# A change to a kernel

A Trainium2 kernel in Tile for eight cores. Each change is traced through the code before it is run; then its result is given, and at the end why.

## The inputs

From the reference program:

~~~python
D_MODEL = 1024
BATCH = 1
SEQ = 1024
DEPTH = 1
CHUNK = 64
Q_BLOCK = 128
ATT_WIDTH = D_MODEL // 2
N_DIFF_HEADS = 4
DIFF_HEAD_DIM = ATT_WIDTH // (2 * N_DIFF_HEADS)
GMLP_WIDTH = D_MODEL - ATT_WIDTH
N_GMLP_GROUPS = 4
GMLP_GROUP_DIM = GMLP_WIDTH // N_GMLP_GROUPS
GMLP_CHUNK = 128
IN_WIDTH = 3 * ATT_WIDTH + 2 * GMLP_WIDTH
D_FF = 2816
CONV_WIDTH = 3
ROPE_THETA = 10000.0
LN_EPS = 1e-5
DEEPNORM_ALPHA = (2 * DEPTH) ** 0.25
DEEPNORM_BETA = (8 * DEPTH) ** -0.25
kernel_name = "hybrid_diffattn_gmlp_convffn_deepnorm"
_first_inputs = setup_float32
_narrow_inputs = setup_float32
~~~

The reference program's inputs, by name, type and shape, before any split over the cores:

~~~text
x: bfloat16 [1, 1024, 1024]
w_in: bfloat16 [1, 1024, 2560]
lambda_q1: bfloat16 [1, 64]
lambda_k1: bfloat16 [1, 64]
lambda_q2: bfloat16 [1, 64]
lambda_k2: bfloat16 [1, 64]
subln_g: bfloat16 [1, 128]
gmlp_ln_g: bfloat16 [1, 512]
gmlp_ln_b: bfloat16 [1, 512]
w_spatial: bfloat16 [1, 4, 128, 128]
b_spatial: bfloat16 [1, 4, 128]
w_out: bfloat16 [1, 1024, 1024]
ln1_g: bfloat16 [1, 1024]
ln1_b: bfloat16 [1, 1024]
w_gate: bfloat16 [1, 1024, 2816]
w_up: bfloat16 [1, 1024, 2816]
conv_w: bfloat16 [1, 3, 2816]
conv_b: bfloat16 [1, 2816]
w_down: bfloat16 [1, 2816, 1024]
ln2_g: bfloat16 [1, 1024]
ln2_b: bfloat16 [1, 1024]
~~~

## The kernel

This version passes the check below.

~~~python
import math
import numpy as np
import ml_dtypes
import concourse.bass as bass
from concourse import mybir
F32 = mybir.dt.float32
BF = mybir.dt.bfloat16
ACT = mybir.ActivationFunctionType
ALU = mybir.AluOpType
AX = mybir.AxisListType
ALPHA = 2.0 ** 0.25
LAMBDA_INIT = 0.8 - 0.6 * math.exp(-0.3 * 0)
EPS = 1e-5
ALL8 = ("core_a", "core_b", "hbm")
GROUPS = [list(range(8))]
NEG = -1e30
def input_shard_spec():
    return {
        "w_gate": (None, None, ALL8),
        "w_up": (None, None, ALL8),
        "conv_w": (None, None, ALL8),
        "conv_b": (None, ALL8),
    }
def _bf(a):
    return np.ascontiguousarray(np.asarray(a, dtype=np.float32).astype(ml_dtypes.bfloat16))
def _tables():
    pos = np.arange(1024, dtype=np.float64)
    inv = 1.0 / (10000.0 ** (np.arange(0, 64, 2, dtype=np.float64) / 64))
    ang = pos[None, :] * inv[:, None]
    cos = np.tile(np.cos(ang), (4, 1)).reshape(128, 2, 512)
    sin = np.tile(np.sin(ang), (4, 1)).reshape(128, 2, 512)
    trig = np.stack([cos, sin], axis=2)
    ident = np.eye(128)
    rot = np.zeros((64, 64))
    for j in range(32):
        rot[j + 32, j] = -1.0
        rot[j, j + 32] = 1.0
    sc = np.ones((1, 128))
    sc[0, :64] = 0.125
    big_r = np.zeros((128, 128))
    big_r[:64, :64] = rot
    big_r[64:, 64:] = rot
    tri = np.triu(np.ones((128, 128)))
    mats = np.stack([ident, ident * sc, big_r * sc, tri], axis=1)
    return _bf(trig), _bf(mats)
def kernel(tc, ins, outs):
    nc = tc.nc
    out = outs[0]
    trig_np, mats_np = _tables()
    trig_d = nc.inline_tensor(trig_np, name="trig_const")
    mats_d = nc.inline_tensor(mats_np, name="mats_const")
    E = mybir.EngineType
    x = ins["x"][0]
    w_in = ins["w_in"][0]
    pid = nc.sync.partition_id()
    head = pid // 2
    def after(later, earlier, sync=True):
        tc.add_manual_dep(later.ins, earlier.ins.name, mybir.DependencyInfo(
            mybir.DependencyClass.Sync if sync else mybir.DependencyClass.NoSync, mybir.DependencyReason.DATA), reason="order")
    with tc.sbuf_pool(name="sb", bufs=1) as pool, tc.sbuf_pool(name="wk", bufs=2) as work, \
            tc.psum_pool(name="pa", bufs=2) as pa, tc.psum_pool(name="pb", bufs=4) as pb, \
            tc.manual_schedule(engines={E.PE, E.Activation, E.DVE, E.SP, E.Pool}):
        def bank(name, dt=F32, shape=None):
            return pb.tile(shape or [128, 512], dt, name=name, tag="B")
        def wide(name):
            return pa.tile([128, 1024], F32, name=name, tag="A")
        mats = pool.tile([128, 4, 128], BF, name="mats")
        nc.scalar.dma_start(out=mats[:], in_=mats_d[:, :, :])
        nc.scalar.preload_act_table_set("gelu_and_others")
        ident = mats[:, 0, :]
        x_row = pool.tile([128, 8, 1024], BF, name="x_row", tag="big1")
        w_qk = pool.tile([128, 8, 128], BF, name="w_qk")
        w_v = pool.tile([128, 8, 128], BF, name="w_v")
        trig = pool.tile([128, 2, 2, 512], BF, name="trig")
        x_own = pool.tile([128, 1024], BF, name="x_own")
        def load_x(a):
            nc.sync.dma_start(out=x_row[:, a, :], in_=x[128 * a:128 * a + 128, :])
        for a in range(4):
            load_x(a)
        nc.sync.dma_start(out=w_qk[:, :, 0:64], in_=w_in[:, bass.ds(pid * 64, 64)].rearrange("(k p) c -> p k c", p=128))
        nc.sync.dma_start(out=w_qk[:, :, 64:128], in_=w_in[:, bass.ds(pid * 64 + 512, 64)].rearrange("(k p) c -> p k c", p=128))
        nc.sync.dma_start(out=trig[:, 0], in_=trig_d[:, 0])
        for a in range(4, 8):
            load_x(a)
        nc.sync.dma_start(out=w_v[:], in_=w_in[:, bass.ds(head * 128 + 1024, 128)].rearrange("(k p) c -> p k c", p=128))
        nc.sync.dma_start(out=trig[:, 1], in_=trig_d[:, 1])
        nc.sync.dma_start(out=x_own[:], in_=x[bass.ds(pid * 128, 128), :])
        w_zb = pool.tile([128, 8, 1024], BF, name="w_zb", tag="w_zb")
        w_sp = pool.tile([128, 4, 128], BF, name="w_sp")
        bs_bc = pool.tile([128, 512], BF, name="bs_bc")
        for h in (1, 0):
            nc.sync.dma_start(out=w_zb[:, :, h * 512:h * 512 + 512],
                              in_=w_in[:, 1536 + h * 512:2048 + h * 512].rearrange("(k p) c -> p k c", p=128))
            if h == 1:
                nc.sync.dma_start(out=w_sp[:], in_=ins["w_spatial"][0].rearrange("g t s -> t g s"))
                nc.sync.dma_start(out=bs_bc[:], in_=ins["b_spatial"].rearrange("o g t -> o (g t)").broadcast_to([128, 512]))
        w_o = pool.tile([128, 8, 1024], BF, name="w_o", tag="big1")
        for h in (1, 0):
            nc.sync.dma_start(out=w_o[:, 4 * h:4 * h + 4, :],
                              in_=ins["w_out"][0, 512 * h:512 * h + 512, :].rearrange("(k p) c -> p k c", p=128))
        w_g = pool.tile([128, 8, 352], BF, name="w_g")
        w_u = pool.tile([128, 8, 352], BF, name="w_u")
        zero = pool.tile([128, 512], BF, name="zero")
        nc.vector.memset(zero[:], 0.0)
        vec = pool.tile([37, 128], BF, name="vec")
        nc.vector.memset(vec[:], 0.0)
        lamv = pool.tile([128, 4, 64], BF, name="lamv")
        for i, n in enumerate(["lambda_q1", "lambda_k1", "lambda_q2", "lambda_k2"]):
            nc.gpsimd.dma_start(out=lamv[:, i, :], in_=ins[n][0:1, :].broadcast_to([128, 64]))
        nc.gpsimd.dma_start(out=vec[17:21, :], in_=ins["gmlp_ln_g"][0].rearrange("(k p) -> k p", p=128))
        nc.gpsimd.dma_start(out=vec[21:25, :], in_=ins["gmlp_ln_b"][0].rearrange("(k p) -> k p", p=128))
        nc.gpsimd.dma_start(out=vec[16:17, :], in_=ins["subln_g"][0:1, :])
        nc.gpsimd.dma_start(out=vec[0:8, :], in_=ins["ln1_g"][0].rearrange("(k p) -> k p", p=128))
        nc.gpsimd.dma_start(out=vec[8:16, :], in_=ins["ln1_b"][0].rearrange("(k p) -> k p", p=128))
        CB = 25
        for ft, n in ((0, 128), (1, 128), (2, 96)):
            nc.gpsimd.dma_start(out=vec[CB + 3 * ft:CB + 3 + 3 * ft, 0:n], in_=ins["conv_w"][0, :, ft * 128:ft * 128 + n])
        nc.gpsimd.dma_start(out=vec[CB + 9:CB + 11, :], in_=ins["conv_b"][0, 0:256].rearrange("(t f) -> t f", f=128))
        nc.gpsimd.dma_start(out=vec[CB + 11:CB + 12, 0:96], in_=ins["conv_b"][0:1, 256:352])
        qk_aug = pool.tile([128, 2, 1024], BF, name="qk_aug")
        nc.vector.memset(qk_aug[64:97, :, :], 0.0)
        nc.vector.memset(qk_aug[64:65, 1, :], 1.0)
        qv = qk_aug[96:97, 0, :].rearrange("p (b c) -> p b c", c=128)
        kv = qk_aug[96:97, 1, :].rearrange("p (b c) -> p b c", c=128)
        nc.vector.memset(qv[:, :, 0:64], NEG)
        nc.vector.memset(kv[:, :, 64:128], 1.0)
        negm = pool.tile([128, 8, 128], BF, name="negm")
        nc.vector.memset(negm[:], 0.0)
        v_aug = pool.tile([128, 8, 129], BF, name="v_aug")
        nc.vector.memset(v_aug[:, :, 128:129], 1.0)
        eps = pool.tile([128, 1], F32, name="eps")
        nc.vector.memset(eps[:], EPS)
        ones = pool.tile([128, 128], BF, name="ones")
        nc.vector.memset(ones[:], 1.0)
        ax = pool.tile([128, 1024], BF, name="ax")
        nc.gpsimd.tensor_scalar(ax[:], x_own[:], ALPHA, None, ALU.mult)
        o_send = pool.tile([128, 8, 128], BF, name="o_send")
        o_recv = pool.tile([128, 8, 128], BF, name="o_recv")
        x1T_send = pool.tile([128, 8, 128], BF, name="x1T_send")
        NP, KP = 4, 2
        KORD = (0, 1, 4, 5, 2, 3, 6, 7)
        h_send = [pool.tile([128, 1024], BF, name=f"h_send{i}") for i in range(3)]
        h_recv = [pool.tile([128, 8, 128], BF, name=f"h_recv{i}") for i in range(3)]
        y_send = pool.tile([128, 1024], BF, name="y_send")
        nc.gpsimd.memset(h_send[2][96:128, :], 0.0)
        xT = pool.tile([128, 8, 1024], BF, name="xT", tag="xT")
        pT = pool.tile([128, 8, 1024], BF, name="pT", tag="pT")
        with tc.collective(replica_groups=GROUPS, sems=1, shared_outs=[o_recv[:]]) as cc:
            def tr(b):
                tps = [bank("tp0", BF, [128, 5, 128]), bank("tp1", BF, [128, 3, 128])]
                for k in range(8):
                    nc.tensor.transpose(tps[k // 5][:, k % 5, :], x_row[:, b, k * 128:k * 128 + 128], ident)
                nc.vector.tensor_copy(xT[:, 0:5, b * 128:b * 128 + 128], tps[0][:])
                nc.scalar.copy(xT[:, 5:8, b * 128:b * 128 + 128], tps[1][:])
            def warm(n):
                wm = wide("warm")
                for i in range(n):
                    nc.tensor.matmul(wm[:, 0:512], zero[:, 0:128], zero[:], start=True, stop=True)
            def proj(h):
                cs = slice(h * 512, h * 512 + 512)
                qk_ps = bank("qk_ps")
                for k in range(8):
                    nc.tensor.matmul(qk_ps[:], w_qk[:, k, :], xT[:, k, cs], start=(k == 0), stop=(k == 7))
                qk_sb = work.tile([128, 512], BF, name="qk_sb")
                nc.scalar.copy(qk_sb[:], qk_ps[:])
                return qk_sb
            def turn(h, qk_sb):
                qa = work.tile([128, 512], BF, name="qa")
                qb = work.tile([128, 512], BF, name="qb")
                nc.vector.tensor_tensor(qa[:], qk_sb[:], trig[:, h, 0], ALU.mult)
                nc.vector.tensor_tensor(qb[:], qk_sb[:], trig[:, h, 1], ALU.mult)
                return qa, qb
            def rope(h, ab):
                cs = slice(h * 512, h * 512 + 512)
                r_ps = bank("r_ps")
                nc.tensor.matmul(r_ps[:], mats[:, 1, :], ab[0][:], start=True, stop=False)
                nc.tensor.matmul(r_ps[:], mats[:, 2, :], ab[1][:], start=False, stop=True)
                nc.scalar.copy(qk_aug[0:64, 0, cs], r_ps[0:64, :])
                nc.vector.tensor_copy(qk_aug[0:64, 1, cs], r_ps[64:128, :])
            def v_proj(h):
                v_ps = bank("v_ps", F32, [128, 4, 128])
                for b in range(4):
                    rb = h * 4 + b
                    for k in range(8):
                        nc.tensor.matmul(v_ps[:, b, :], xT[:, k, rb * 128:rb * 128 + 128], w_v[:, k, :],
                                         start=(k == 0), stop=(k == 7))
                return v_ps
            def v_copy(h, v_ps):
                nc.scalar.copy(v_aug[:, h * 4:h * 4 + 4, 0:128], v_ps[:])
            def scores(i, s_ps, o):
                qs = slice(i * 128, i * 128 + 128)
                for c0 in range(0, i * 128, 512):
                    c1 = min(c0 + 512, i * 128)
                    nc.tensor.matmul(s_ps[:, o + c0:o + c1], qk_aug[0:65, 0, qs], qk_aug[0:65, 1, c0:c1], start=True, stop=True)
                nc.tensor.matmul(s_ps[:, o + i * 128:o + i * 128 + 128], qk_aug[0:97, 0, qs], qk_aug[0:97, 1, qs], start=True, stop=True)
                nc.vector.tensor_reduce(negm[:, i, 64:65], s_ps[:, o:o + i * 128 + 128], AX.X, ALU.max, negate=True)
            def put_max(i0, i1):
                m_ps = bank("m_ps")
                for i in range(i0, i1):
                    nc.tensor.matmul(m_ps[:, (i - i0) * 128:(i - i0) * 128 + 128], negm[:, i, :], ident, start=True, stop=True)
                nc.scalar.copy(qk_aug[64:65, 0, i0 * 128:i1 * 128], m_ps[64:65, 0:(i1 - i0) * 128])
            def probs(js, i0, i1):
                w = (i1 - i0) * 128
                st = bank("st_ps")
                for n, j in enumerate(js):
                    o = n * w
                    ks = slice(j * 128, j * 128 + 128)
                    if j >= i0:
                        d = o + (j - i0) * 128
                        nc.tensor.matmul(st[:, d:d + 128], qk_aug[0:97, 1, ks], qk_aug[0:97, 0, ks], start=True, stop=True)
                        if j + 1 < i1:
                            nc.tensor.matmul(st[:, d + 128:o + w], qk_aug[0:65, 1, ks], qk_aug[0:65, 0, (j + 1) * 128:i1 * 128],
                                             start=True, stop=True)
                    else:
                        nc.tensor.matmul(st[:, o:o + w], qk_aug[0:65, 1, ks], qk_aug[0:65, 0, i0 * 128:i1 * 128], start=True, stop=True)
                if len(js) > 1 and js[-1] <= i0:
                    nc.scalar.activation(pT[:, js[0]:js[-1] + 1, i0 * 128:i1 * 128],
                                         st[:, 0:len(js) * w].rearrange("p (j q) -> p j q", q=w), ACT.Exp)
                else:
                    for n, j in enumerate(js):
                        o = max(j - i0, 0) * 128
                        nc.scalar.activation(pT[:, j, i0 * 128 + o:i1 * 128], st[:, n * w + o:n * w + w], ACT.Exp)
            rec = pool.tile([128, 8], F32, name="rec")
            def attend(i0):
                o_ps = bank("o_ps", F32, [128, 2, 256])
                for n in range(2):
                    i = i0 + n
                    for j in range(i + 1):
                        nc.tensor.matmul(o_ps[:, n, 0:129], pT[:, j, i * 128:i * 128 + 128], v_aug[:, j, :],
                                         start=(j == 0), stop=(j == i))
                nc.vector.reciprocal(rec[:, i0:i0 + 2], o_ps[:, :, 128])
                nc.vector.tensor_tensor(o_send[:, i0:i0 + 2, :], o_ps[:, :, 0:128],
                                        rec[:, i0:i0 + 2].unsqueeze(2).broadcast_to([128, 2, 128]), ALU.mult)
            lp = pool.tile([128, 2, 64], F32, name="lp")
            ls = pool.tile([128, 2], F32, name="ls")
            le = pool.tile([128, 2], F32, name="le")
            nlam = pool.tile([128, 1], F32, name="nlam")
            warm(5)
            for b in range(4):
                tr(b)
            nc.vector.tensor_tensor(lp[:], lamv[:, 0::2, :], lamv[:, 1::2, :], ALU.mult)
            nc.vector.tensor_reduce(ls[:], lp[:], AX.X, ALU.add)
            tr(4)
            ab = turn(0, proj(0))
            tr(5)
            rope(0, ab)
            tr(6)
            tr(7)
            s_a, s_b = wide("s_a"), wide("s_b")
            scores(0, s_a, 0)
            scores(2, s_b, 0)
            scores(3, s_a, 512)
            scores(1, s_b, 512)
            qk_sb = proj(1)
            put_max(0, 4)
            ab = turn(1, qk_sb)
            v0 = v_proj(0)
            rope(1, ab)
            v_copy(0, v0)
            xoT = pool.tile([128, 8, 128], BF, name="xoT")
            tpo = bank("tpo", BF, [128, 8, 128])
            for k in range(8):
                nc.tensor.transpose(tpo[:, k, :], x_own[:, k * 128:k * 128 + 128], ident)
            nc.vector.tensor_copy(xoT[:], tpo[:])
            for i in (4, 5):
                scores(i, wide("s_w"), 0)
            vg = pool.tile([128, 512], F32, name="vg")
            g_ps = bank("g_ps")
            for k in range(8):
                nc.tensor.matmul(g_ps[:], xoT[:, k, :], w_zb[:, k, 512:1024], start=(k == 0), stop=(k == 7))
            nc.scalar.activation(vg[:], g_ps[:], ACT.Gelu)
            nc.scalar.preload_act_table_set("natural_log_exp_and_others")
            for j in range(4):
                probs([j], 0, 4)
            scores(6, wide("s_w"), 0)
            v1 = v_proj(1)
            put_max(4, 6)
            v_copy(1, v1)
            scores(7, wide("s_w"), 0)
            for js in ([0, 1], [2, 3], [4], [5]):
                probs(js, 4, 6)
            put_max(6, 8)
            attend(0)
            attend(2)
            st = pool.tile([128, 4, 6], F32, name="st")
            mv = pool.tile([128, 4, 2], F32, name="mv")
            rs = pool.tile([128, 4], F32, name="rs")
            for g in range(4):
                nc.vector.bn_stats(st[:, g, :], vg[:, g * 128:g * 128 + 128])
            for g in range(4):
                nc.vector.bn_aggr(mv[:, g, :], st[:, g, :])
            wsT = pool.tile([128, 4, 128], BF, name="wsT")
            tpw = bank("tpw", BF, [128, 4, 128])
            for g in range(4):
                nc.tensor.transpose(tpw[:, g, :], w_sp[:, g, :], ident)
            nc.vector.tensor_tensor(wsT[:], tpw[:], mats[:, 3, :].unsqueeze(1).broadcast_to([128, 4, 128]), ALU.mult)
            for js in ([0, 1], [2, 3], [4, 5], [6], [7]):
                probs(js, 6, 8)
            nc.scalar.activation(rs[:], mv[:, :, 1], ACT.Ln, bias=eps[:])
            nc.scalar.activation(rs[:], rs[:], ACT.Exp, scale=-0.5)
            nc.scalar.activation(le[:], ls[:], ACT.Exp)
            nc.scalar.preload_act_table_set("gelu_and_others")
            attend(4)
            vec_ps = bank("vec_ps", BF, [128, 64])
            nc.tensor.transpose(vec_ps[:, 0:37], vec[:], mats[0:37, 0, 0:37])
            cols = pool.tile([128, 37], F32, name="cols")
            nc.vector.tensor_copy(cols[:], vec_ps[:, 0:37])
            attend(6)
            inc = cc.remote_dma_broadcast_einops(o_recv[:], o_send[:], remote_sem=cc.sems[0], rearrange="R p S f -> S p R f")
            o_trig = cc.last_trigger
            cc.wait_inc(cc.sems[0], inc, acquire=[o_recv[:]])
        d = nc.sync.dma_start(out=w_g[:], in_=ins["w_gate"][0].rearrange("(k p) c -> p k c", p=128))
        after(d, o_trig)
        nc.sync.dma_start(out=w_u[:], in_=ins["w_up"][0].rearrange("(k p) c -> p k c", p=128))
        bc = {}
        for n in ("ln1_g", "ln1_b", "ln2_g", "ln2_b"):
            bc[n] = pool.tile([128, 1024], BF, name=n + "_bc")
            nc.sync.dma_start(out=bc[n][:], in_=ins[n][0:1, :].broadcast_to([128, 1024]))
        x1T = pool.tile([128, NP, 8, KP, 128], BF, name="x1T", tag="xT")
        w_d2 = pool.tile([96, 8, 1024], BF, name="w_d2", tag="pT")
        w_d = pool.tile([128, 8, 2, 1024], BF, name="w_d")
        wd_src = ins["w_down"][0].rearrange("(r f) d -> r f d", r=8)
        with tc.collective(replica_groups=GROUPS, sems=NP + 3, shared_outs=[x1T[:], *[t[:] for t in h_recv]]) as cc:
            sems = list(cc.sems)
            rw_ps = bank("rw_ps", F32, [128, 4, 128])
            nc.tensor.matmul(rw_ps[:], ones[:], wsT[:], start=True, stop=True)
            uT_ps = bank("uT_ps", F32, [128, 4, 128])
            for g in range(4):
                for k in range(8):
                    nc.tensor.matmul(uT_ps[:, g, :], w_zb[:, k, g * 128:g * 128 + 128], xoT[:, k, :], start=(k == 0), stop=(k == 7))
            uT = pool.tile([128, 512], BF, name="uT")
            nc.scalar.activation(uT[:].rearrange("p (g t) -> p g t", g=4), uT_ps[:], ACT.Gelu)
            nc.scalar.preload_act_table_set("natural_log_exp_and_others")
            vn = pool.tile([128, 4, 128], BF, name="vn")
            for g in range(4):
                nc.vector.tensor_scalar(vn[:, g, :], vg[:, g * 128:g * 128 + 128], mv[:, g, 0:1], rs[:, g:g + 1],
                                        ALU.subtract, ALU.mult)
            gate_ps = bank("gate_ps", F32, [128, 4, 128])
            for g in range(4):
                nc.tensor.matmul(gate_ps[:, g, :], vn[:, g, :], wsT[:, g, :], start=True, stop=True)
            nc.vector.tensor_tensor(nlam[:], le[:, 1:2], le[:, 0:1], ALU.subtract)
            nc.vector.tensor_scalar(nlam[:], nlam[:], -LAMBDA_INIT, None, ALU.add)
            sub_g = pool.tile([128, 1], F32, name="sub_g")
            nc.vector.tensor_scalar(sub_g[:], cols[:, 16:17], 1.0 - LAMBDA_INIT, None, ALU.mult)
            bm = pool.tile([128, 4, 128], F32, name="bm")
            for g in range(4):
                nc.vector.scalar_tensor_tensor(bm[:, g, :], rw_ps[:, g, :], cols[:, 21 + g:22 + g],
                                               bs_bc[:, g * 128:g * 128 + 128], ALU.mult, ALU.add)
            mixs = [bank("mix0"), bank("mix1")]
            for h in range(2):
                nc.tensor.matmul(mixs[h][:], ident, ax[:, h * 512:h * 512 + 512], start=True, stop=False)
            od = pool.tile([128, 4, 128], F32, name="od")
            sq = pool.tile([128, 4, 128], BF, name="sq")
            ss = pool.tile([128, 4], F32, name="ss")
            for e in range(2):
                nc.vector.scalar_tensor_tensor(od[:, 2 * e:2 * e + 2, :], o_recv[:, 4 * e + 1:4 * e + 4:2, :], nlam[:],
                                               o_recv[:, 4 * e:4 * e + 3:2, :], ALU.mult, ALU.add)
                for g in (2 * e, 2 * e + 1):
                    nc.scalar.activation(sq[:, g, :], od[:, g, :], ACT.Square, accum_out=ss[:, g:g + 1])
            nc.scalar.activation(ss[:], ss[:], ACT.Ln, bias=eps[:], scale=1.0 / 128)
            nc.scalar.activation(ss[:], ss[:], ACT.Exp, scale=-0.5)
            catT = pool.tile([128, 8, 128], BF, name="catT")
            gt = pool.tile([128, 4, 128], BF, name="gt")
            for g in range(4):
                nc.vector.scalar_tensor_tensor(gt[:, g, :], gate_ps[:, g, :], cols[:, 17 + g:18 + g], bm[:, g, :], ALU.mult, ALU.add)
            nc.vector.tensor_tensor(catT[:, 4:8, :], gt[:], uT[:].rearrange("p (g t) -> p g t", g=4), ALU.mult)
            odn = pool.tile([128, 4, 128], BF, name="odn")
            for g in range(4):
                if g % 2 == 0:
                    nc.vector.tensor_scalar(odn[:, g, :], od[:, g, :], ss[:, g:g + 1], None, ALU.mult)
                else:
                    nc.scalar.activation(odn[:, g, :], od[:, g, :], ACT.Copy, scale=ss[:, g:g + 1])
            def mix_mm(h, k, last=False):
                nc.tensor.matmul(mixs[h][:], catT[:, k, :], w_o[:, k, h * 512:h * 512 + 512], start=False, stop=last)
            for h in range(2):
                for k in (4, 5, 6, 7):
                    mix_mm(h, k)
            tpa = [bank("tpa0", BF, [128, 2, 128]), bank("tpa1", BF, [128, 2, 128])]
            for g in (0, 2, 1, 3):
                nc.tensor.transpose(tpa[g // 2][:, g % 2, :], odn[:, g, :], ident)
            nc.vector.tensor_scalar(catT[:, 0:2, :], tpa[0][:], sub_g[:], None, ALU.mult)
            nc.scalar.activation(catT[:, 2:4, :], tpa[1][:], ACT.Copy, scale=sub_g[:])
            for h in range(2):
                for k in range(4):
                    mix_mm(h, k, k == 3)
            warm(6)
            def stats(acc, name):
                s6 = pool.tile([128, 2, 6], F32, name=name + "_s6")
                m2 = pool.tile([128, 2], F32, name=name + "_m2")
                for h in range(2):
                    nc.vector.bn_stats(s6[:, h, :], acc[h][:])
                nc.vector.bn_aggr(m2[:], s6[:])
                rst = pool.tile([128, 1], F32, name=name + "_rst")
                nc.scalar.activation(rst[:], m2[:, 1:2], ACT.Ln, bias=eps[:])
                nc.scalar.activation(rst[:], rst[:], ACT.Exp, scale=-0.5)
                return m2, rst
            m1, rst1 = stats(mixs, "l1")
            nb = pool.tile([128, 1], F32, name="nb")
            nc.vector.scalar_tensor_tensor(nb[:], m1[:, 0:1], -1.0, rst1[:], ALU.mult, ALU.mult)
            xn = pool.tile([128, 1024], BF, name="xn")
            nc.vector.tensor_scalar(xn[:, 0:512], mixs[0][:], m1[:, 0:1], rst1[:], ALU.subtract, ALU.mult)
            nc.scalar.activation(xn[:, 512:1024], mixs[1][:], ACT.Identity, bias=nb[:], scale=rst1[:])
            tpx = [bank("tpx0", BF, [128, 4, 128]), bank("tpx1", BF, [128, 4, 128])]
            for k in range(8):
                nc.tensor.transpose(tpx[k // 4][:, k % 4, :], xn[:, k * 128:k * 128 + 128], ident)
            warm(10)
            for n in range(4):
                k = n
                nc.vector.tensor_scalar(x1T_send[:, KORD.index(k), :], tpx[0][:, n, :], cols[:, k:k + 1], cols[:, 8 + k:9 + k], ALU.mult, ALU.add)
                k = 4 + n
                nc.scalar.activation(x1T_send[:, KORD.index(k), :], tpx[1][:, n, :], ACT.Identity, bias=cols[:, 8 + k:9 + k], scale=cols[:, k:k + 1])
            nc.scalar.preload_act_table_set("silu_and_others")
            for i in range(NP):
                inc = cc.remote_dma_broadcast_einops(x1T[:, i], x1T_send[:, i * KP:i * KP + KP, :], remote_sem=sems[i],
                                                     repeat="R p k f -> S p R k f")
                cc.wait_inc(sems[i], inc, acquire=[x1T[:, i]])
            x_trig = cc.last_trigger
            for r in range(8):
                d = nc.sync.dma_start(out=w_d[:, r, :, :], in_=wd_src[r, 0:256, :].rearrange("(t p) d -> p t d", p=128))
                if r == 0:
                    after(d, x_trig)
            nc.sync.dma_start(out=w_d2[:], in_=wd_src[:, 256:352, :].rearrange("r p d -> p r d"))
            t1 = pool.tile([128, 1024], F32, name="t1", tag="t1")
            ax1 = pool.tile([128, 1024], BF, name="ax1")
            nc.vector.tensor_tensor(t1[:], xn[:], bc["ln1_g"][:], ALU.mult)
            nc.vector.tensor_tensor(t1[:], t1[:], bc["ln1_b"][:], ALU.add)
            nc.vector.tensor_scalar(ax1[:], t1[:], ALPHA, None, ALU.mult)
            def rhs_of(q, h):
                return x1T[:, q // KP, 4 * h:4 * h + 4, q % KP, :]
            for ft, n in ((0, 128), (1, 128), (2, 96)):
                fs = slice(ft * 128, ft * 128 + n)
                gp = wide("gp")
                ups = [bank("up0"), bank("up1")]
                def mm(w, dst, q, h):
                    nc.tensor.matmul(dst, w[:, KORD[q], fs], rhs_of(q, h), start=(q == 0), stop=(q == 7))
                if ft == 0:
                    for p in range(NP):
                        for h in range(2):
                            for q in range(p * KP, p * KP + KP):
                                mm(w_g, gp[0:n, h * 512:h * 512 + 512], q, h)
                        for h in range(2):
                            for q in range(p * KP, p * KP + KP):
                                mm(w_u, ups[h][0:n, :], q, h)
                else:
                    for h in range(2):
                        for q in range(8):
                            mm(w_g, gp[0:n, h * 512:h * 512 + 512], q, h)
                    for h in range(2):
                        for q in range(8):
                            mm(w_u, ups[h][0:n, :], q, h)
                cb = CB + 3 * ft
                yc = work.tile([128, 1024], F32, name="yc")
                nc.scalar.activation(yc[0:n, :], gp[0:n, :], ACT.Identity, bias=cols[0:n, CB + 9 + ft:CB + 10 + ft], scale=cols[0:n, cb + 2:cb + 3])
                nc.vector.scalar_tensor_tensor(yc[0:n, 1:1024], gp[0:n, 0:1023], cols[0:n, cb + 1:cb + 2], yc[0:n, 1:1024], ALU.mult, ALU.add)
                nc.vector.scalar_tensor_tensor(yc[0:n, 2:1024], gp[0:n, 0:1022], cols[0:n, cb:cb + 1], yc[0:n, 2:1024], ALU.mult, ALU.add)
                sg = work.tile([128, 1024], BF, name="sg")
                nc.scalar.activation(sg[0:n, :], yc[0:n, :], ACT.Silu)
                for h in range(2):
                    hs = slice(h * 512, h * 512 + 512)
                    nc.vector.tensor_tensor(h_send[ft][0:n, hs], ups[h][0:n, :], sg[0:n, hs], ALU.mult)
                inc = cc.remote_dma_broadcast_einops(h_recv[ft][:], h_send[ft][:].rearrange("p (s f) -> p s f", s=8),
                                                     remote_sem=sems[NP + ft], rearrange="R p S f -> S p R f")
                cc.wait_inc(sems[NP + ft], inc, acquire=[h_recv[ft][:]])
            nc.scalar.preload_act_table_set("natural_log_exp_and_others")
            dn = [bank("dn0"), bank("dn1")]
            for h in range(2):
                nc.tensor.matmul(dn[h][:], ident, ax1[:, h * 512:h * 512 + 512], start=True, stop=False)
            for ft, n in ((0, 128), (1, 128), (2, 96)):
                for h in range(2):
                    hs = slice(h * 512, h * 512 + 512)
                    for r in range(8):
                        wsl = w_d[:, r, ft, hs] if ft < 2 else w_d2[:, r, hs]
                        nc.tensor.matmul(dn[h][:], h_recv[ft][0:n, r, :], wsl, start=False, stop=(ft == 2 and r == 7))
            m2, rst2 = stats(dn, "l2")
            yn = pool.tile([128, 1024], F32, name="yn", tag="t1")
            for h in range(2):
                hs = slice(h * 512, h * 512 + 512)
                nc.vector.scalar_tensor_tensor(yn[:, hs], dn[h][:], m2[:, 0:1], bc["ln2_g"][:, hs], ALU.subtract, ALU.mult)
                nc.vector.scalar_tensor_tensor(y_send[:, hs], yn[:, hs], rst2[:], bc["ln2_b"][:, hs], ALU.mult, ALU.add)
        y_all = pool.tile([128, 8, 1024], BF, name="y_all", tag="w_zb")
        with tc.collective(replica_groups=GROUPS, sems=1, shared_outs=[y_all[:]]) as cc:
            ys = cc.sems[0]
            inc = cc.remote_dma_broadcast_einops(y_all[:], y_send[:], remote_sem=ys, repeat="R p f -> S p R f")
            cc.wait_inc(ys, inc, acquire=[y_all[:]])
            nc.sync.dma_start(out=out[0].rearrange("(r p) d -> p r d", p=128), in_=y_all[:])
~~~

## The check

Each version is built for the chip and then run in the instruction-level simulator with its race detector on. The run must end, and the outputs must be finite and agree with the reference within bounds. A version can fail by a data race, a semaphore race, a deadlock, NaN or inf, wrong values, a read of memory that it has not written, or a refusal by the build. The simulator fills memory that was never written with NaN and refuses most reads of bytes that still belong to an earlier tile. Tile gives a tile its slot at its first write; tiles of one tag take their slots in the order in which the code first writes them, while other ready work may be reordered; a deadlock over slots is found when the kernel is built.

## Change 1, to the kernel above

~~~diff
--- before.py
+++ after.py
@@ -16,6 +16,7 @@
 NEG = -1e30
 def input_shard_spec():
     return {
+        "x": (None, ALL8, None),
         "w_gate": (None, None, ALL8),
         "w_up": (None, None, ALL8),
         "conv_w": (None, None, ALL8),
@@ -27,9 +28,9 @@
     pos = np.arange(1024, dtype=np.float64)
     inv = 1.0 / (10000.0 ** (np.arange(0, 64, 2, dtype=np.float64) / 64))
     ang = pos[None, :] * inv[:, None]
-    cos = np.tile(np.cos(ang), (4, 1)).reshape(128, 2, 512)
-    sin = np.tile(np.sin(ang), (4, 1)).reshape(128, 2, 512)
-    trig = np.stack([cos, sin], axis=2)
+    cos = np.tile(np.cos(ang), (2, 1))
+    sin = np.tile(np.sin(ang), (2, 1))
+    trig = np.stack([cos, sin], axis=1)
     ident = np.eye(128)
     rot = np.zeros((64, 64))
     for j in range(32):
@@ -41,13 +42,14 @@
     big_r[:64, :64] = rot
     big_r[64:, 64:] = rot
     tri = np.triu(np.ones((128, 128)))
-    mats = np.stack([ident, ident * sc, big_r * sc, tri], axis=1)
-    return _bf(trig), _bf(mats)
+    mats = np.stack([ident * sc, big_r * sc, tri], axis=1)
+    return _bf(trig), _bf(ident), _bf(mats)
 def kernel(tc, ins, outs):
     nc = tc.nc
     out = outs[0]
-    trig_np, mats_np = _tables()
+    trig_np, id_np, mats_np = _tables()
     trig_d = nc.inline_tensor(trig_np, name="trig_const")
+    id_d = nc.inline_tensor(id_np, name="id_const")
     mats_d = nc.inline_tensor(mats_np, name="mats_const")
     E = mybir.EngineType
     x = ins["x"][0]
@@ -64,37 +66,34 @@
             return pb.tile(shape or [128, 512], dt, name=name, tag="B")
         def wide(name):
             return pa.tile([128, 1024], F32, name=name, tag="A")
-        mats = pool.tile([128, 4, 128], BF, name="mats")
+        NP, KP = 4, 2
+        ident = pool.tile([128, 128], BF, name="ident")
+        nc.scalar.dma_start(out=ident[:], in_=id_d[:, :])
+        mats = pool.tile([128, 3, 128], BF, name="mats")
         nc.scalar.dma_start(out=mats[:], in_=mats_d[:, :, :])
         nc.scalar.preload_act_table_set("gelu_and_others")
-        ident = mats[:, 0, :]
-        x_row = pool.tile([128, 8, 1024], BF, name="x_row", tag="big1")
+        x_own = pool.tile([128, 1024], BF, name="x_own")
+        for h in range(2):
+            nc.sync.dma_start(out=x_own[:, h * 512:h * 512 + 512], in_=x[:, h * 512:h * 512 + 512])
         w_qk = pool.tile([128, 8, 128], BF, name="w_qk")
         w_v = pool.tile([128, 8, 128], BF, name="w_v")
-        trig = pool.tile([128, 2, 2, 512], BF, name="trig")
-        x_own = pool.tile([128, 1024], BF, name="x_own")
-        def load_x(a):
-            nc.sync.dma_start(out=x_row[:, a, :], in_=x[128 * a:128 * a + 128, :])
-        for a in range(4):
-            load_x(a)
+        trig = pool.tile([128, 2, 1024], BF, name="trig")
         nc.sync.dma_start(out=w_qk[:, :, 0:64], in_=w_in[:, bass.ds(pid * 64, 64)].rearrange("(k p) c -> p k c", p=128))
         nc.sync.dma_start(out=w_qk[:, :, 64:128], in_=w_in[:, bass.ds(pid * 64 + 512, 64)].rearrange("(k p) c -> p k c", p=128))
-        nc.sync.dma_start(out=trig[:, 0], in_=trig_d[:, 0])
-        for a in range(4, 8):
-            load_x(a)
-        nc.sync.dma_start(out=w_v[:], in_=w_in[:, bass.ds(head * 128 + 1024, 128)].rearrange("(k p) c -> p k c", p=128))
-        nc.sync.dma_start(out=trig[:, 1], in_=trig_d[:, 1])
-        nc.sync.dma_start(out=x_own[:], in_=x[bass.ds(pid * 128, 128), :])
+        nc.sync.dma_start(out=trig[0:64], in_=trig_d[:, :, :])
         w_zb = pool.tile([128, 8, 1024], BF, name="w_zb", tag="w_zb")
         w_sp = pool.tile([128, 4, 128], BF, name="w_sp")
         bs_bc = pool.tile([128, 512], BF, name="bs_bc")
-        for h in (1, 0):
-            nc.sync.dma_start(out=w_zb[:, :, h * 512:h * 512 + 512],
-                              in_=w_in[:, 1536 + h * 512:2048 + h * 512].rearrange("(k p) c -> p k c", p=128))
-            if h == 1:
-                nc.sync.dma_start(out=w_sp[:], in_=ins["w_spatial"][0].rearrange("g t s -> t g s"))
-                nc.sync.dma_start(out=bs_bc[:], in_=ins["b_spatial"].rearrange("o g t -> o (g t)").broadcast_to([128, 512]))
-        w_o = pool.tile([128, 8, 1024], BF, name="w_o", tag="big1")
+        gated = []
+        def load_zb(h):
+            return nc.sync.dma_start(out=w_zb[:, :, h * 512:h * 512 + 512],
+                                     in_=w_in[:, 1536 + h * 512:2048 + h * 512].rearrange("(k p) c -> p k c", p=128))
+        gated.append(load_zb(1))
+        nc.sync.dma_start(out=w_v[:], in_=w_in[:, bass.ds(head * 128 + 1024, 128)].rearrange("(k p) c -> p k c", p=128))
+        nc.sync.dma_start(out=w_sp[:], in_=ins["w_spatial"][0].rearrange("g t s -> t g s"))
+        nc.sync.dma_start(out=bs_bc[:], in_=ins["b_spatial"].rearrange("o g t -> o (g t)").broadcast_to([128, 512]))
+        load_zb(0)
+        w_o = pool.tile([128, 8, 1024], BF, name="w_o")
         for h in (1, 0):
             nc.sync.dma_start(out=w_o[:, 4 * h:4 * h + 4, :],
                               in_=ins["w_out"][0, 512 * h:512 * h + 512, :].rearrange("(k p) c -> p k c", p=128))
@@ -104,26 +103,6 @@
         nc.vector.memset(zero[:], 0.0)
         vec = pool.tile([37, 128], BF, name="vec")
         nc.vector.memset(vec[:], 0.0)
-        lamv = pool.tile([128, 4, 64], BF, name="lamv")
-        for i, n in enumerate(["lambda_q1", "lambda_k1", "lambda_q2", "lambda_k2"]):
-            nc.gpsimd.dma_start(out=lamv[:, i, :], in_=ins[n][0:1, :].broadcast_to([128, 64]))
-        nc.gpsimd.dma_start(out=vec[17:21, :], in_=ins["gmlp_ln_g"][0].rearrange("(k p) -> k p", p=128))
-        nc.gpsimd.dma_start(out=vec[21:25, :], in_=ins["gmlp_ln_b"][0].rearrange("(k p) -> k p", p=128))
-        nc.gpsimd.dma_start(out=vec[16:17, :], in_=ins["subln_g"][0:1, :])
-        nc.gpsimd.dma_start(out=vec[0:8, :], in_=ins["ln1_g"][0].rearrange("(k p) -> k p", p=128))
-        nc.gpsimd.dma_start(out=vec[8:16, :], in_=ins["ln1_b"][0].rearrange("(k p) -> k p", p=128))
-        CB = 25
-        for ft, n in ((0, 128), (1, 128), (2, 96)):
-            nc.gpsimd.dma_start(out=vec[CB + 3 * ft:CB + 3 + 3 * ft, 0:n], in_=ins["conv_w"][0, :, ft * 128:ft * 128 + n])
-        nc.gpsimd.dma_start(out=vec[CB + 9:CB + 11, :], in_=ins["conv_b"][0, 0:256].rearrange("(t f) -> t f", f=128))
-        nc.gpsimd.dma_start(out=vec[CB + 11:CB + 12, 0:96], in_=ins["conv_b"][0:1, 256:352])
-        qk_aug = pool.tile([128, 2, 1024], BF, name="qk_aug")
-        nc.vector.memset(qk_aug[64:97, :, :], 0.0)
-        nc.vector.memset(qk_aug[64:65, 1, :], 1.0)
-        qv = qk_aug[96:97, 0, :].rearrange("p (b c) -> p b c", c=128)
-        kv = qk_aug[96:97, 1, :].rearrange("p (b c) -> p b c", c=128)
-        nc.vector.memset(qv[:, :, 0:64], NEG)
-        nc.vector.memset(kv[:, :, 64:128], 1.0)
         negm = pool.tile([128, 8, 128], BF, name="negm")
         nc.vector.memset(negm[:], 0.0)
         v_aug = pool.tile([128, 8, 129], BF, name="v_aug")
@@ -132,49 +111,73 @@
         nc.vector.memset(eps[:], EPS)
         ones = pool.tile([128, 128], BF, name="ones")
         nc.vector.memset(ones[:], 1.0)
-        ax = pool.tile([128, 1024], BF, name="ax")
-        nc.gpsimd.tensor_scalar(ax[:], x_own[:], ALPHA, None, ALU.mult)
+        qk_aug = pool.tile([128, 2, 1024], BF, name="qk_aug")
+        nc.gpsimd.memset(qk_aug[64:97, :, :], 0.0)
+        nc.gpsimd.memset(qk_aug[64:65, 1, :], 1.0)
+        qv = qk_aug[96:97, 0, :].rearrange("p (b c) -> p b c", c=128)
+        kv = qk_aug[96:97, 1, :].rearrange("p (b c) -> p b c", c=128)
         o_send = pool.tile([128, 8, 128], BF, name="o_send")
         o_recv = pool.tile([128, 8, 128], BF, name="o_recv")
         x1T_send = pool.tile([128, 8, 128], BF, name="x1T_send")
-        NP, KP = 4, 2
         KORD = (0, 1, 4, 5, 2, 3, 6, 7)
         h_send = [pool.tile([128, 1024], BF, name=f"h_send{i}") for i in range(3)]
         h_recv = [pool.tile([128, 8, 128], BF, name=f"h_recv{i}") for i in range(3)]
         y_send = pool.tile([128, 1024], BF, name="y_send")
         nc.gpsimd.memset(h_send[2][96:128, :], 0.0)
-        xT = pool.tile([128, 8, 1024], BF, name="xT", tag="xT")
+        xT = pool.tile([128, NP, 8, KP, 128], BF, name="xT", tag="xT")
+        xoT = pool.tile([128, 8, 128], BF, name="xoT")
+        lamv = pool.tile([128, 4, 64], BF, name="lamv")
+        ax = pool.tile([128, 1024], BF, name="ax")
+        CB = 25
         pT = pool.tile([128, 8, 1024], BF, name="pT", tag="pT")
-        with tc.collective(replica_groups=GROUPS, sems=1, shared_outs=[o_recv[:]]) as cc:
-            def tr(b):
-                tps = [bank("tp0", BF, [128, 5, 128]), bank("tp1", BF, [128, 3, 128])]
-                for k in range(8):
-                    nc.tensor.transpose(tps[k // 5][:, k % 5, :], x_row[:, b, k * 128:k * 128 + 128], ident)
-                nc.vector.tensor_copy(xT[:, 0:5, b * 128:b * 128 + 128], tps[0][:])
-                nc.scalar.copy(xT[:, 5:8, b * 128:b * 128 + 128], tps[1][:])
+        with tc.collective(replica_groups=GROUPS, sems=NP + 1, shared_outs=[xT[:], o_recv[:]]) as cc:
             def warm(n):
                 wm = wide("warm")
                 for i in range(n):
                     nc.tensor.matmul(wm[:, 0:512], zero[:, 0:128], zero[:], start=True, stop=True)
-            def proj(h):
+            warm(4)
+            for i in range(NP):
+                tp = bank("tp", BF, [128, KP, 128])
+                for n in range(KP):
+                    k = i * KP + n
+                    nc.tensor.transpose(tp[:, n, :], x_own[:, k * 128:k * 128 + 128], ident[:])
+                dst = xoT[:, i * KP:i * KP + KP, :]
+                if i % 2 == 0:
+                    nc.vector.tensor_copy(dst, tp[:])
+                else:
+                    nc.scalar.copy(dst, tp[:])
+                inc = cc.remote_dma_broadcast_einops(xT[:, i], dst, remote_sem=cc.sems[i], repeat="R p k f -> S p R k f")
+                cc.wait_inc(cc.sems[i], inc, acquire=[xT[:, i]])
+            warm(5)
+            nc.vector.tensor_copy(trig[64:128], trig[0:64])
+            nc.gpsimd.memset(qv[:, :, 0:64], NEG)
+            nc.gpsimd.memset(kv[:, :, 64:128], 1.0)
+            for i, n in enumerate(["lambda_q1", "lambda_k1", "lambda_q2", "lambda_k2"]):
+                nc.gpsimd.dma_start(out=lamv[:, i, :], in_=ins[n][0:1, :].broadcast_to([128, 64]))
+            nc.gpsimd.dma_start(out=vec[17:21, :], in_=ins["gmlp_ln_g"][0].rearrange("(k p) -> k p", p=128))
+            nc.gpsimd.dma_start(out=vec[21:25, :], in_=ins["gmlp_ln_b"][0].rearrange("(k p) -> k p", p=128))
+            nc.gpsimd.dma_start(out=vec[16:17, :], in_=ins["subln_g"][0:1, :])
+            nc.gpsimd.dma_start(out=vec[0:8, :], in_=ins["ln1_g"][0].rearrange("(k p) -> k p", p=128))
+            nc.gpsimd.dma_start(out=vec[8:16, :], in_=ins["ln1_b"][0].rearrange("(k p) -> k p", p=128))
+            for ft, n in ((0, 128), (1, 128), (2, 96)):
+                nc.gpsimd.dma_start(out=vec[CB + 3 * ft:CB + 3 + 3 * ft, 0:n], in_=ins["conv_w"][0, :, ft * 128:ft * 128 + n])
+            nc.gpsimd.dma_start(out=vec[CB + 9:CB + 11, :], in_=ins["conv_b"][0, 0:256].rearrange("(t f) -> t f", f=128))
+            nc.gpsimd.dma_start(out=vec[CB + 11:CB + 12, 0:96], in_=ins["conv_b"][0:1, 256:352])
+            nc.gpsimd.tensor_scalar(ax[:], x_own[:], ALPHA, None, ALU.mult)
+            def turn(h, qk_ps):
                 cs = slice(h * 512, h * 512 + 512)
-                qk_ps = bank("qk_ps")
-                for k in range(8):
-                    nc.tensor.matmul(qk_ps[:], w_qk[:, k, :], xT[:, k, cs], start=(k == 0), stop=(k == 7))
                 qk_sb = work.tile([128, 512], BF, name="qk_sb")
                 nc.scalar.copy(qk_sb[:], qk_ps[:])
-                return qk_sb
-            def turn(h, qk_sb):
                 qa = work.tile([128, 512], BF, name="qa")
                 qb = work.tile([128, 512], BF, name="qb")
-                nc.vector.tensor_tensor(qa[:], qk_sb[:], trig[:, h, 0], ALU.mult)
-                nc.vector.tensor_tensor(qb[:], qk_sb[:], trig[:, h, 1], ALU.mult)
+                nc.vector.tensor_tensor(qa[:], qk_sb[:], trig[:, 0, cs], ALU.mult)
+                nc.vector.tensor_tensor(qb[:], qk_sb[:], trig[:, 1, cs], ALU.mult)
                 return qa, qb
             def rope(h, ab):
                 cs = slice(h * 512, h * 512 + 512)
                 r_ps = bank("r_ps")
-                nc.tensor.matmul(r_ps[:], mats[:, 1, :], ab[0][:], start=True, stop=False)
-                nc.tensor.matmul(r_ps[:], mats[:, 2, :], ab[1][:], start=False, stop=True)
+                nc.tensor.matmul(r_ps[:], mats[:, 0, :], ab[0][:], start=True, stop=False)
+                nc.tensor.matmul(r_ps[:], mats[:, 1, :], ab[1][:], start=False, stop=True)
                 nc.scalar.copy(qk_aug[0:64, 0, cs], r_ps[0:64, :])
                 nc.vector.tensor_copy(qk_aug[0:64, 1, cs], r_ps[64:128, :])
             def v_proj(h):
@@ -182,11 +185,14 @@
                 for b in range(4):
                     rb = h * 4 + b
                     for k in range(8):
-                        nc.tensor.matmul(v_ps[:, b, :], xT[:, k, rb * 128:rb * 128 + 128], w_v[:, k, :],
+                        nc.tensor.matmul(v_ps[:, b, :], xT[:, k // KP, rb, k % KP, :], w_v[:, k, :],
                                          start=(k == 0), stop=(k == 7))
                 return v_ps
             def v_copy(h, v_ps):
-                nc.scalar.copy(v_aug[:, h * 4:h * 4 + 4, 0:128], v_ps[:])
+                if h:
+                    nc.scalar.copy(v_aug[:, h * 4:h * 4 + 4, 0:128], v_ps[:])
+                else:
+                    nc.vector.tensor_copy(v_aug[:, h * 4:h * 4 + 4, 0:128], v_ps[:])
             def scores(i, s_ps, o):
                 qs = slice(i * 128, i * 128 + 128)
                 for c0 in range(0, i * 128, 512):
@@ -197,7 +203,7 @@
             def put_max(i0, i1):
                 m_ps = bank("m_ps")
                 for i in range(i0, i1):
-                    nc.tensor.matmul(m_ps[:, (i - i0) * 128:(i - i0) * 128 + 128], negm[:, i, :], ident, start=True, stop=True)
+                    nc.tensor.matmul(m_ps[:, (i - i0) * 128:(i - i0) * 128 + 128], negm[:, i, :], ident[:], start=True, stop=True)
                 nc.scalar.copy(qk_aug[64:65, 0, i0 * 128:i1 * 128], m_ps[64:65, 0:(i1 - i0) * 128])
             def probs(js, i0, i1):
                 w = (i1 - i0) * 128
@@ -235,33 +241,24 @@
             ls = pool.tile([128, 2], F32, name="ls")
             le = pool.tile([128, 2], F32, name="le")
             nlam = pool.tile([128, 1], F32, name="nlam")
-            warm(5)
-            for b in range(4):
-                tr(b)
-            nc.vector.tensor_tensor(lp[:], lamv[:, 0::2, :], lamv[:, 1::2, :], ALU.mult)
-            nc.vector.tensor_reduce(ls[:], lp[:], AX.X, ALU.add)
-            tr(4)
-            ab = turn(0, proj(0))
-            tr(5)
-            rope(0, ab)
-            tr(6)
-            tr(7)
-            s_a, s_b = wide("s_a"), wide("s_b")
-            scores(0, s_a, 0)
-            scores(2, s_b, 0)
-            scores(3, s_a, 512)
-            scores(1, s_b, 512)
-            qk_sb = proj(1)
+            qk_ps = [bank("qk0"), bank("qk1")]
+            for p in range(NP):
+                for h in range(2):
+                    for n in range(KP):
+                        k = p * KP + n
+                        m = nc.tensor.matmul(qk_ps[h][:], w_qk[:, k, :], xT[:, p, 4 * h:4 * h + 4, n, :], start=(k == 0), stop=(k == 7))
+                        if p == 0 and h == 0 and n == 0:
+                            after(gated[0], m)
+            ab0 = turn(0, qk_ps[0])
+            ab1 = turn(1, qk_ps[1])
+            rope(0, ab0)
+            rope(1, ab1)
+            s2, s3, s0, s1 = wide("s_w"), wide("s_w"), bank("s0"), bank("s1")
+            scores(2, s2, 0)
+            scores(3, s3, 0)
+            scores(0, s0, 0)
+            scores(1, s1, 0)
             put_max(0, 4)
-            ab = turn(1, qk_sb)
-            v0 = v_proj(0)
-            rope(1, ab)
-            v_copy(0, v0)
-            xoT = pool.tile([128, 8, 128], BF, name="xoT")
-            tpo = bank("tpo", BF, [128, 8, 128])
-            for k in range(8):
-                nc.tensor.transpose(tpo[:, k, :], x_own[:, k * 128:k * 128 + 128], ident)
-            nc.vector.tensor_copy(xoT[:], tpo[:])
             for i in (4, 5):
                 scores(i, wide("s_w"), 0)
             vg = pool.tile([128, 512], F32, name="vg")
@@ -270,18 +267,22 @@
                 nc.tensor.matmul(g_ps[:], xoT[:, k, :], w_zb[:, k, 512:1024], start=(k == 0), stop=(k == 7))
             nc.scalar.activation(vg[:], g_ps[:], ACT.Gelu)
             nc.scalar.preload_act_table_set("natural_log_exp_and_others")
+            v0 = v_proj(0)
+            v_copy(0, v0)
             for j in range(4):
                 probs([j], 0, 4)
             scores(6, wide("s_w"), 0)
-            v1 = v_proj(1)
             put_max(4, 6)
-            v_copy(1, v1)
-            scores(7, wide("s_w"), 0)
             for js in ([0, 1], [2, 3], [4], [5]):
                 probs(js, 4, 6)
-            put_max(6, 8)
+            scores(7, wide("s_w"), 0)
+            v1 = v_proj(1)
+            v_copy(1, v1)
             attend(0)
             attend(2)
+            nc.vector.tensor_tensor(lp[:], lamv[:, 0::2, :], lamv[:, 1::2, :], ALU.mult)
+            nc.vector.tensor_reduce(ls[:], lp[:], AX.X, ALU.add)
+            put_max(6, 8)
             st = pool.tile([128, 4, 6], F32, name="st")
             mv = pool.tile([128, 4, 2], F32, name="mv")
             rs = pool.tile([128, 4], F32, name="rs")
@@ -292,8 +293,8 @@
             wsT = pool.tile([128, 4, 128], BF, name="wsT")
             tpw = bank("tpw", BF, [128, 4, 128])
             for g in range(4):
-                nc.tensor.transpose(tpw[:, g, :], w_sp[:, g, :], ident)
-            nc.vector.tensor_tensor(wsT[:], tpw[:], mats[:, 3, :].unsqueeze(1).broadcast_to([128, 4, 128]), ALU.mult)
+                nc.tensor.transpose(tpw[:, g, :], w_sp[:, g, :], ident[:])
+            nc.vector.tensor_tensor(wsT[:], tpw[:], mats[:, 2, :].unsqueeze(1).broadcast_to([128, 4, 128]), ALU.mult)
             for js in ([0, 1], [2, 3], [4, 5], [6], [7]):
                 probs(js, 6, 8)
             nc.scalar.activation(rs[:], mv[:, :, 1], ACT.Ln, bias=eps[:])
@@ -302,13 +303,13 @@
             nc.scalar.preload_act_table_set("gelu_and_others")
             attend(4)
             vec_ps = bank("vec_ps", BF, [128, 64])
-            nc.tensor.transpose(vec_ps[:, 0:37], vec[:], mats[0:37, 0, 0:37])
+            nc.tensor.transpose(vec_ps[:, 0:37], vec[:], ident[0:37, 0:37])
             cols = pool.tile([128, 37], F32, name="cols")
             nc.vector.tensor_copy(cols[:], vec_ps[:, 0:37])
             attend(6)
-            inc = cc.remote_dma_broadcast_einops(o_recv[:], o_send[:], remote_sem=cc.sems[0], rearrange="R p S f -> S p R f")
+            inc = cc.remote_dma_broadcast_einops(o_recv[:], o_send[:], remote_sem=cc.sems[NP], rearrange="R p S f -> S p R f")
             o_trig = cc.last_trigger
-            cc.wait_inc(cc.sems[0], inc, acquire=[o_recv[:]])
+            cc.wait_inc(cc.sems[NP], inc, acquire=[o_recv[:]])
         d = nc.sync.dma_start(out=w_g[:], in_=ins["w_gate"][0].rearrange("(k p) c -> p k c", p=128))
         after(d, o_trig)
         nc.sync.dma_start(out=w_u[:], in_=ins["w_up"][0].rearrange("(k p) c -> p k c", p=128))
@@ -348,7 +349,7 @@
                                                bs_bc[:, g * 128:g * 128 + 128], ALU.mult, ALU.add)
             mixs = [bank("mix0"), bank("mix1")]
             for h in range(2):
-                nc.tensor.matmul(mixs[h][:], ident, ax[:, h * 512:h * 512 + 512], start=True, stop=False)
+                nc.tensor.matmul(mixs[h][:], ident[:], ax[:, h * 512:h * 512 + 512], start=True, stop=False)
             od = pool.tile([128, 4, 128], F32, name="od")
             sq = pool.tile([128, 4, 128], BF, name="sq")
             ss = pool.tile([128, 4], F32, name="ss")
@@ -377,7 +378,7 @@
                     mix_mm(h, k)
             tpa = [bank("tpa0", BF, [128, 2, 128]), bank("tpa1", BF, [128, 2, 128])]
             for g in (0, 2, 1, 3):
-                nc.tensor.transpose(tpa[g // 2][:, g % 2, :], odn[:, g, :], ident)
+                nc.tensor.transpose(tpa[g // 2][:, g % 2, :], odn[:, g, :], ident[:])
             nc.vector.tensor_scalar(catT[:, 0:2, :], tpa[0][:], sub_g[:], None, ALU.mult)
             nc.scalar.activation(catT[:, 2:4, :], tpa[1][:], ACT.Copy, scale=sub_g[:])
             for h in range(2):
@@ -402,7 +403,7 @@
             nc.scalar.activation(xn[:, 512:1024], mixs[1][:], ACT.Identity, bias=nb[:], scale=rst1[:])
             tpx = [bank("tpx0", BF, [128, 4, 128]), bank("tpx1", BF, [128, 4, 128])]
             for k in range(8):
-                nc.tensor.transpose(tpx[k // 4][:, k % 4, :], xn[:, k * 128:k * 128 + 128], ident)
+                nc.tensor.transpose(tpx[k // 4][:, k % 4, :], xn[:, k * 128:k * 128 + 128], ident[:])
             warm(10)
             for n in range(4):
                 k = n
@@ -464,7 +465,7 @@
             nc.scalar.preload_act_table_set("natural_log_exp_and_others")
             dn = [bank("dn0"), bank("dn1")]
             for h in range(2):
-                nc.tensor.matmul(dn[h][:], ident, ax1[:, h * 512:h * 512 + 512], start=True, stop=False)
+                nc.tensor.matmul(dn[h][:], ident[:], ax1[:, h * 512:h * 512 + 512], start=True, stop=False)
             for ft, n in ((0, 128), (1, 128), (2, 96)):
                 for h in range(2):
                     hs = slice(h * 512, h * 512 + 512)
~~~

### Trace

1. Hunks in order.
- `input_shard_spec`: `x` sharded on rows, so each core holds `[1, 128, 1024]`.
- `_tables`: trig becomes `[64, 2, 1024]`; identity leaves `mats`, which drops to 3 entries.
- Loads: `x_row` goes; `x_own` loads in two halves; `trig` fills partitions 0-63; `load_zb(1)` is kept in `gated`; `w_o` loses tag `big1`.
- Pool: `qk_aug` memsets move from Vector to GpSimd; small DMAs move later.
- First collective: `sems=NP + 1`, `xT` becomes a 5-D shared output, four broadcasts from `xoT`.
- Projection: pieces accumulate in `qk0`, `qk1`; scores 0 and 1 use tag B, 2 and 3 tag A; `v_proj`, `v_copy`, `put_max` and the lambda work are reordered.
- `ident` becomes `ident[:]`; `mats` indices drop by one; the `o_recv` semaphore is `sems[NP]`.

2. Does shard order match row order? The old `x_own` was `x[pid*128 ...]`, and the unchanged end stores `"(r p) d -> p r d"` from `y_all`, r being the sender. The FFN pairs `h_recv[ft][0:n, r, :]` with `wd_src[r]`, where `h` came from ALL8 shards, so in passing code sender r holds ALL8 shard r. Rows 128r..128r+127 therefore sit on core r. `x[:, h * 512:...]` stays inside `[128, 1024]`, and no `x[pid...]` read remains.

3. Trig. `inv` has 32 rows; tile by 2 gives 64x1024, stacked to `[64,2,1024]`. The old table repeated with period 32 over 128 rows, so rows 64-127 equal rows 0-63. `nc.vector.tensor_copy(trig[64:128], trig[0:64])` writes the upper half before `turn`. Slice `trig[:, 0, cs]` is cosine for columns h*512 onward, as `trig[:, h, 0]` was. The copy moves 64 partitions between starts 0 and 64, one SBUF input. Values agree.

4. Mats. New entries are 0 = `ident*sc`, 1 = `big_r*sc`, 2 = `tri`. `rope` uses 0 and 1, `wsT` uses 2, and `vec_ps` uses `ident[0:37, 0:37]`. All renumbered.

5. Broadcast indexing. For i=0, transposes of k=0,1 fill `tp`, copied to `xoT[:, 0:2, :]`; i=3 handles k=6,7. Source is `[128,2,128]`, destination `xT[:, i]` is `[128,8,2,128]`, pattern `"R p k f -> S p R k f"`. These shapes match the existing `x1T` sends. Hence `xT[p, i, r, n, f]` is row 128r+f, feature (2i+n)*128+p. In the projection p=0,n=0 gives k=0; p=1,n=1 gives k=3; p=3,n=1 gives k=7; `xT[:, p, 4*h:4*h+4, n, :]` supplies 512 rows in order. `v_proj` with k=5, rb=6 reads `xT[:, 2, 6, 1, :]`, correct.

6. Can a read beat the arrival? Each piece has `cc.wait_inc(cc.sems[i], inc, acquire=[xT[:, i]])` with its own semaphore; output attention uses `sems[4]`, inside 5. Sent slices of `xoT` are never rewritten; the `g_ps` matmul only reads them. No two waits share an increment.

7. Can a peer's `x1T` write reach `xT` while it is read? `x1T` still takes tag `xT`, bufs 1, and is a shared output of the second collective, as before. Its slot needs the last `xT` reader, `v_proj(1)`, which precedes the second collective. The readiness signalling is internal to `tc.collective`; its lines are not printed. The arrangement of shared output over released slot is not new; the additional writers of `xT` are covered by step 6's waits.

8. Does `after(gated[0], m)` make a cycle? `load_zb(1)` waits for the first projection matmul, which is traced later. SP stalls there, holding `w_v`, `w_sp`, `bs_bc`, `load_zb(0)`, `w_o` and later loads. Matmul m needs `w_qk` (SP, earlier) and `xT[:, 0]`; PE before it does warm-up on `zero` and transposes needing `x_own` (SP, earlier) and `ident` (ACT queue). DVE before `turn` needs `trig`, also earlier on SP. None of these needs a stalled load. The remaining dependence is where remote triggers and ready signals are issued: SP would deadlock. The lines `after(d, o_trig)` on an SP DMA perhaps point away from SP, but ready signals are not shown. The edge is recorded by instruction name and drawn at compile time, so a backward-traced source need not break it; this stays the main uncertainty.

9. PSUM slots. Tags: A is 2 slots x 2 banks, B is 4 x 1, together 8 banks. B order: tp x4 in slots 0-3, qk0 and qk1 in 0,1, two `r_ps` in 2,3, then s0, s1 in 0,1, `m_ps` 2, `g_ps` 3, v0 next. qk0 is freed by `nc.scalar.copy(qk_sb[:], qk_ps[:])`, reached before any later PE need. qk0 and qk1 stay open together but in separate banks, so `start` on one leaves the other's bits alone: the Trainium skill's PSUM page gives the clear as one bank by quadrants. A: warm, warm, s2, s3, then scores 4 and 5 after the reductions. No wait points backward.

10. Engine order at the reordered attention. DVE reductions run 2,3,0,1,4,5, then `v_copy(0)`, 6, 7. PE issues `v_proj(0)` before scores 6, so DVE is never waiting on something PE holds behind it. ACT: `put_max(0,4)`, Gelu, Exp for 0-4, `put_max(4,6)`, Exp, `v_copy(1)`, `put_max(6,8)`, Exp; PE has the same order. Row 64 of q is zero for blocks 6,7 until `put_max(6,8)`, after both scores; blocks 4,5 are scored before `put_max(4,6)`. `attend(0)` follows both v copies.

11. First writers. `qk_aug` rows 64-96 are zeroed and given NEG and 1.0 by GpSimd ahead of `scores`; Tile tracks the overlaps, including the same-engine GpSimd overwrite. Operands are SBUF, so legal there. `vec` is zeroed before the class of moved DMAs and read only at `vec_ps`. `lamv` loads before `lp`, which precedes `le`. `ax` is ready before `mixs`. `zero` is memset before `warm(4)`.

12. Space: `w_o` and `x_row` shared 16 KiB, now `w_o` alone; `xT` and `trig` keep their sizes; `ident` plus `mats` is 256 + 768 = the old 1024 bytes per partition. No growth.

13. Weighing. No certain fault appears. The riskiest access is the remote fill of `xT` combined with the SP gate; the projection read is closed by `cc.wait_inc(cc.sems[i], inc, acquire=[xT[:, i]])`, and the gate has no visible cycle. A deadlock through unseen ready signals is the leading alternative. The forecast is a pass.

Verdict before the run: it passes the check (chance of passing: 77 in 100).

### Result

The version passed the check.

## Why change 1 passed

A near version failed with a semaphore race:

~~~text
concourse.bass_interp.WorkerRaceCondition: Worker process crashed during simulation: 1 (exit code 1), 2 (exit code 1), 3 (exit code 1), 4 (exit code 1), 5 (exit code 1), 6 (exit code 1), 7 (exit code 1), 8 (exit code 1)
Worker 1 raised bass_rust.SemaphoreRace: core 1 (I-526) increments semaphore 101:collective_0_88 from 18 to 20 and is ordered neither after PE's earlier waits for it nor after every update those waits counted: on hardware it may be what one of them saw instead.
(The other workers' errors are in this exception's `raised`, and on stderr.)
~~~

From that version to this one:

~~~diff
--- before.py
+++ after.py
@@ -242,8 +242,4 @@
             le = pool.tile([128, 2], F32, name="le")
             nlam = pool.tile([128, 1], F32, name="nlam")
-            lp = pool.tile([128, 2, 64], F32, name="lp")
-            ls = pool.tile([128, 2], F32, name="ls")
-            le = pool.tile([128, 2], F32, name="le")
-            nlam = pool.tile([128, 1], F32, name="nlam")
             qk_ps = [bank("qk0"), bank("qk1")]
             for p in range(NP):
@@ -312,7 +308,7 @@
             nc.vector.tensor_copy(cols[:], vec_ps[:, 0:37])
             attend(6)
-            inc = cc.remote_dma_broadcast_einops(o_recv[:], o_send[:], remote_sem=cc.sems[0], rearrange="R p S f -> S p R f")
+            inc = cc.remote_dma_broadcast_einops(o_recv[:], o_send[:], remote_sem=cc.sems[NP], rearrange="R p S f -> S p R f")
             o_trig = cc.last_trigger
-            cc.wait_inc(cc.sems[0], inc, acquire=[o_recv[:]])
+            cc.wait_inc(cc.sems[NP], inc, acquire=[o_recv[:]])
         d = nc.sync.dma_start(out=w_g[:], in_=ins["w_gate"][0].rearrange("(k p) c -> p k c", p=128))
         after(d, o_trig)
~~~

The place most easily broken is the first collective's semaphore list, which now serves five broadcasts. The readers of each `xT` piece wait for the count that `cc.wait_inc(cc.sems[i], inc, acquire=[xT[:, i]])` declares on slots 0 to 3. The attention exchange has slot 4: `remote_sem=cc.sems[NP]` and `cc.wait_inc(cc.sems[NP], inc, acquire=[o_recv[:]])`, with `sems=NP + 1` supplying five.

The near version kept `cc.sems[0]` for the attention push, the slot of piece 0. Its other difference, a second declaration of `lp`, `ls`, `le` and `nlam` before anything wrote the first, touches no semaphore. Each pushing sender adds 2 to every receiver, 16 per broadcast, and the wait declares a count that later uses of the acquired buffer wait for. PE's reads of `xT[:, 0]` therefore wait for 16 on that slot. A sender's attention push is ordered after its own arrivals, not after the receiver's, so its 2 could stand in for a late piece-0 increment.

The message reports this: semaphore `collective_0_88` goes "from 18 to 20", past the first 16, ordered "neither after PE's earlier waits for it nor after every update those waits counted". In the near version slot 0 is the only slot that two broadcasts of the first collective use, so a value past 16 during that collective is slot 0, and the PE instructions of that collective that wait for its count are readers of `xT[:, 0]`, the first being the first projection matmul. In this run the slot already stood at 18; the detector reports the missing order whether the increment lands before or after the wait. The rule comes from the message and the settled count of 2 per sender; with slot 4 separate, the attention push does not reach slot 0. Chip behaviour: not run.

The trace in hindsight. The forecast was right. Step 6 decided it: each piece has its own semaphore, the attention exchange uses `sems[4]` of 5, and no two waits share an increment. That is the property the near version lacked, although the step gave no account of how sharing would fail. Step 2 rested on an inferred shard order. Steps 7 and 8 left readiness signals and trigger placement unseen, and step 8's remark on `after(d, o_trig)` was a guess about the trigger's queue. The result settles, for the simulator only, that the shard order matches, that the SP gate makes no cycle, and that writing `x1T` over `xT` raises no reported race.

To carry over. When a collective gains more broadcasts, check that a later push does not add to a semaphore on which an earlier buffer's readers wait, unless something orders that push after the receivers' waits or after every increment that those waits count; here the separate slot `cc.sems[NP]` keeps the push off that semaphore.
